# A change to a kernel

A Trainium2 kernel in raw Bass. Each change is traced through the code before it is run; then its result is given, and at the end why.

## The inputs

From the reference program:

~~~python
D_MODEL = 1024
BATCH = 1
SEQ = 128
DEPTH = 2
DEC_BATCH = 1
DEC_SEQ = 256
PAST_LEN = 128
GRID_W = 64
N_ATTN_LAYERS = (DEPTH + 1) // 2
N_FOURIER_LAYERS = DEPTH // 2
HEAD_DIM = 64
ATTN_WIDTH = D_MODEL // 2
N_HEADS = ATTN_WIDTH // HEAD_DIM
N_KV_HEADS = N_HEADS // 4
KV_GROUPS = N_HEADS // N_KV_HEADS
KV_WIDTH = N_KV_HEADS * HEAD_DIM
WINDOW = 128
Q_BLOCK = 128
POOL_WINDOWS = (2, 4, 8, 16)
POOL_GROUPS = len(POOL_WINDOWS)
POOL_WIDTH = D_MODEL // 2
POOL_GROUP_DIM = POOL_WIDTH // POOL_GROUPS
MIX_IN_A = ATTN_WIDTH + 2 * KV_WIDTH + POOL_WIDTH
MIX_OUT_A = ATTN_WIDTH + POOL_WIDTH
FOURIER_GROUPS = 4
FOURIER_WIDTH = D_MODEL
FOURIER_GROUP_DIM = FOURIER_WIDTH // FOURIER_GROUPS
N_EXPERT_GROUPS = 4
EXPERTS_PER_GROUP = 4
N_EXPERTS = N_EXPERT_GROUPS * EXPERTS_PER_GROUP
TOP_K = 2
D_EXPERT = D_MODEL // 2
ROPE_THETA = 10000.0
EPS = 1e-6
NEG = -1e30
kernel_name = "hybrid_dit_window_pool_fourier_hmoe_step"
~~~

The reference program's inputs, by name, type and shape:

~~~text
x_prompt: float32 [1, 128, 1024]
x_sample: float32 [1, 256, 1024]
cache_k: float32 [1, 1, 128, 2, 64]
cache_v: float32 [1, 1, 128, 2, 64]
c: float32 [1, 1024]
c_ctx: float32 [1024]
ada_w: float32 [2, 1024, 6144]
ada_b: float32 [2, 6144]
norm_mix: float32 [2, 1024]
norm_ffn: float32 [2, 1024]
a_w_in: float32 [1, 1024, 1280]
a_q_norm: float32 [1, 64]
a_k_norm: float32 [1, 64]
a_sink: float32 [1, 8]
pool_w: float32 [1, 4, 128, 128]
pool_scale: float32 [1, 512]
a_w_out: float32 [1, 1024, 1024]
f_w_in: float32 [1, 1024, 1024]
f_w_out: float32 [1, 1024, 1024]
router_g_w: float32 [2, 1024, 4]
router_g_b: float32 [2, 4]
router_e_w: float32 [2, 1024, 16]
router_e_b: float32 [2, 16]
moe_w1: float32 [2, 16, 1024, 512]
moe_w3: float32 [2, 16, 1024, 512]
moe_w2: float32 [2, 16, 512, 1024]
~~~

## The kernel

This version passes the check below. Parts that the changes do not touch are left out, as marked.

~~~python
from contextlib import ExitStack
import concourse.bass as bass
from concourse import mybir
import numpy as np
F32 = mybir.dt.float32
F32R = mybir.dt.float32r
BF16 = mybir.dt.bfloat16
I32 = mybir.dt.int32
ALU = mybir.AluOpType
ACT = mybir.ActivationFunctionType
AX = mybir.AxisListType
P = 128
D = 1024
KT = D // P
L = 2
SEQ = 128
DEC = 256
TOK = SEQ + DEC
NT = TOK // P
PAST = 128
# ... lines 21 to 36 left out
FG = 4
FD = D // FG
HALF = 512
BLK = 64
PAIRS = 2 * TOK
NPAIR = NE // 2
# ... lines 43 to 45 left out
END_PARTS = [(0, HALF), (HALF, HALF + HALF // 2), (HALF + HALF // 2, D)]
# ... lines 47 to 52 left out
NS = 7
SLOT = KT * HALF
ADA_C = 6 * D // HALF
W_IN_COLS = [512, 256, 512]
ADA = [(0, n) for n in range(10)] + [(1, n) for n in (0, 1, 2, 3, 6, 7, 8, 9)] + [(0, 10), (0, 11)] + \
      [(1, n) for n in (4, 5, 10, 11)]
GATE_CHUNKS = (4, 5, 10, 11)
JOINED_BANK = 6
# ... lines 61 to 71 stand in the diff
    p = np.arange(P)
# ... lines 73 to 79 stand in the diff
    out["row_low"], out["row_sign"] = low, 1 - 2 * low
    rows = {
        "iota": np.arange(QUAD),
# ... lines 83 to 86 left out
        "first": BLK * np.arange(NE),
# ... lines 88 to 119 left out
FH = FD // 2
# ... lines 121 to 148 left out
    at, out = 0, {}
# ... lines 150 to 158 left out
        self.banks, self.at, self.filled = banks, 0, 0
        self.emptied = {"act": 0, "dve": 0}
        self.last = {}
# ... lines 162 to 166 left out
        before = None
# ... lines 168 to 172 left out
        self.last[bank] = key
# ... lines 174 to 185 left out
    def add(self, key, who, bank=None):
        self.fill(key, who, bank)
        self.empty(key)
# ... lines 189 to 191 left out
        self.at = 0
        self.last = {}
def plan():
    t = Turns(list(range(7)))
    marks, of_gather = {}, {}
    def ada_product(n):
        if n not in LAST_OF:
            t.add(("ada", n), "dve" if n in GATES else "act")
            return
        last = LAST_OF[n]
        if n == FIRST_OF[n]:
            t.fill(("ada", last), "act", bank=JOINED_BANK, whole=False)
        if n < last:
            t.part(("ada", n), ("ada", last))
        else:
            t.whole(("ada", last))
            t.empty(("ada", last))
    def ada_read(n):
        if ADA[n][1] in GATE_CHUNKS:
            for k in range(2):
                t.add(("gate", n, k), "act")
        else:
            t.add(("adaT", n), "dve")
    def ada(n0, n1):
        for n in range(n0, n1):
            ada_product(n)
            if n > n0:
                ada_read(n - 1)
        ada_read(n1 - 1)
# ... lines 221 to 223 left out
                step(("norm", s, t_, q), "dve" if q else "act")
    def project(l):
# ... lines 226 to 231 stand in the diff
        ada_product(LAST_GATE[l])
        for h in range(2):
            t.fill(("tokens", l, 0, h), "dve")
        norm(2 * l + 1, 2)
        for h in range(2):
            t.empty(("tokens", l, 0, h))
# ... lines 238 to 240 left out
    def route(l):
# ... lines 242 to 244 left out
        first = t.next_bank(0)
# ... lines 246 to 297 left out
    t.at = 1
# ... lines 299 to 311 left out
    ada_read(5)
# ... lines 313 to 315 left out
    def scores(i, half):
        for n in range(4 * half, 4 * half + 4):
            t.add(("score", i, n), "dve")
    def values(i, half):
        for n in range(4 * half, 4 * half + 4):
            t.add(("PT", i, n), "act")
        if half:
            t.add(("oT", i), "dve", bank=7)
    scores(0, 0)
    scores(0, 1)
    ada_product(7)
    ada_product(8)
    scores(1, 0)
    ada_product(9)
    values(0, 0)
    scores(1, 1)
    ada_read(9)
    ada_product(10)
# ... lines 334 to 352 stand in the diff
    marks[0] = dict(t.emptied)
    t.all_free()
    t.fill(("ada", 21), "dve")
# ... lines 356 to 363 left out
    t.empty(("ada", 21))
# ... lines 365 to 375 left out
    for g in range(FG):
# ... lines 377 to 382 left out
    project(1)
# ... lines 384 to 386 left out
def build(nc, x_prompt, x_sample, cache_k, cache_v, ada_w,
          a_w_in, a_q_norm, a_k_norm, a_sink, pool_w, a_w_out, f_w_in, f_w_out,
          router_g_w, router_g_b, router_e_w, router_e_b, moe_w1, moe_w3, moe_w2,
          row_in, const, att_const, four_const, y_prompt, y_sample, new_k, new_v):
    turn, marks, of_gather = plan()
    ada_items = [ada_w[l, n] for l, n in ADA]
    w_in_items, at = [], 0
    for n in W_IN_COLS:
# ... lines 395 to 413 stand in the diff
    R_MIX, R_FFN, R_CCTX, R_C, R_PS = 0, L * KT, 2 * L * KT, 2 * L * KT + KT, 2 * L * KT + 2 * KT
    N_ROWS = R_PS + NPG
    N_BROWS = L * 6 * KT
    ctx = ExitStack()
    with ctx:
# ... lines 419 to 421 left out
        start, end = {}, [slab_at]
        def sb(name, shape, dt=F32):
            start[name] = end[0]
            n = int(np.prod(shape[1:])) * (2 if dt == BF16 else 4)
            end[0] += (n + 31) // 32 * 32
            assert end[0] <= slab_at + slab, (name, end[0] - slab_at - slab)
            return nc.alloc_sbuf_tensor_at(name, shape, dt, offset=start[name])
        def sb_over(name, shape, dt, of, skip=0):
            return nc.alloc_sbuf_tensor_at(name, shape, dt, offset=start[of] + 4 * skip)
        def sem(name):
            return ctx.enter_context(nc.semaphore(name))
        ring = sb("ring", [P, NS, SLOT])
        x = sb("x", [P, NT, D])
        h = sb("h", [P, NT, D])
        T = sb("T", [P, KT, TOK])
        Z = sb("Z", [P, 7424])
        gate_b = sb("gate_b", [P, 2, D])
        special = sb("special", [P, max(N_ATT, N_FOUR)])
        cst = sb("cst", [P, N_CONST])
        before_bf, ones_bf = (sb(f"{k}_bf", [P, P], BF16)[:, :] for k in ("before", "ones"))
        Ms = sb("Ms", [P, NT + 1, NE], BF16)
        ada_row = sb("ada_row", [P, 2, HALF])
        rows = sb("rows", [N_ROWS, P])
        rows_silu = sb("rows_silu", [N_ROWS, P])
        brows = sb("brows", [N_BROWS, P])
# ... lines 447 to 452 stand in the diff
        sink_in = sb("sink_in", [P, NH])
        sink = sb("sink", [P, NH])
        qk_gain = sb("qk_gain", [P, 2, HD])
        pool_ws = sb("pool_ws", [P, NPG, P])
        ckT_in = sb("ckT_in", [P, KVW])
        cv = sb("cv", [P, KVW])
        stat = sb("stat", [P, 2, NT])
        first_squares = sb("first_squares", [P, 2, NT])
        z = Z[:, 0:NT * ZW].rearrange("p (t n) -> p t n", t=NT)
        at = NT * ZW
        qT = Z[:, at:at + 4 * TOK].rearrange("p (c n) -> p c n", c=4)
        at += 4 * TOK
        kT = Z[:, at:at + TOK + PAST]
        at += TOK + PAST
        PT = Z[:, at:at + 4 * TOK].rearrange("p (b n) -> p b n", b=4)
        at += 4 * TOK
        small = sb("small", [P, 160])
        ssq, rsq = small[:, 96:126], small[:, 128:158]
        PC = sb("PC", [P, NH, P])
        pooled = PC[:, 0:6, :].rearrange("p a n -> p (a n)").rearrange("p (b n) -> p b n", b=2)
        assert at <= 7424
        zeros = Z[:, at - P - HALF:at]
# ... lines 475 to 492 left out
        VW = 2 * FH + 1
        def times(half, row):
            out = []
            for at, n, first in ((0, SEQ, 0), (CTX_T, DEC, SEQ)):
                out.append((half[:, at:at + n // 2 + 1], row[:, first:first + n // 2 + 1], False))
# ... lines 498 to 503 stand in the diff
            at += n
            return Z[:, at - n:at]
        at = 0
# ... lines 507 to 521 left out
        h_high.append(sb_over("h_high3", [P, D - HIGH_SPLIT], F32R, "Z", high_at))
# ... lines 523 to 575 left out
        def con(name, n=None):
            a, w = CONST[name]
            return cst[:, a:a + w]
# ... lines 579 to 584 left out
        ident = con("ident")
        banks = [ctx.enter_context(nc.psum_tensor(f"bank{i}", [P, HALF], F32)) for i in range(8)]
# ... lines 587 to 591 left out
        arrived = [sem(f"arrived{i}") for i in range(NS)]
        arrived_late = [sem(f"arrived_late{i}") for i in range(NS)]
# ... lines 594 to 599 left out
        full = sem("full")
        act_emptied = sem("act_emptied")
        dve_emptied = sem("dve_emptied")
# ... lines 603 to 608 stand in the diff
        gate_high = sem("gate_high")
        h_high_out = sem("h_high_out")
# ... lines 611 to 659 left out
        def in_halves(n):
# ... lines 661 to 663 left out
            return NS <= 6 * p + m < 3 * 6 or p == NPAIR - 1
        def late_count(n):
            return 16 * sum(in_halves(i) for i in range(n % NS, n + 1, NS))
        def last_use(n, half=1):
            if expert_item(n):
                l, p, m = expert_item(n)
                if m < 4:
                    return pairs[l]["up_full" if half else "up_half"], 2 * p + m // 2 + 1
# ... lines 672 to 686 stand in the diff
            bank, n, who, k, before = turn[key]
            taken[who] += 1
            assert k == taken[who], "an engine empties its banks in the plan's order"
            e.wait_ge(full, n)
# ... lines 691 to 701 left out
        def _(sp):
            def weights(n, src):
                if n >= NS:
                    sp.wait_ge(*last_use(n - NS))
                sp.dma_start(ring[:, n % NS, 0:src.shape[1]], src).then_inc(arrived[n % NS], 16)
# ... lines 707 to 723 left out
            def z_part(j):
                w = KT * W_IN_COLS[0] // 4
                landed = z_weights[j] if j < 3 else arrived[N_WIN[0]]
                sp.dma_start(ring[:, N_WIN[0], w * j:w * (j + 1)], w_in_items[0][:, w * j:w * (j + 1)]).then_inc(landed, 16)
            sp.dma_start(ring[:, 0, 0:SLOT // 2], before0[0][:, 0:SLOT // 2]).then_inc(ada_first, 16)
            sp.dma_start(ring[:, 0, SLOT // 2:], before0[0][:, SLOT // 2:]).then_inc(arrived[0], 16)
# ... lines 730 to 744 left out
            for l in range(L):
                n0, s, o = n_exp[l], pairs[l], overs[l]
# ... lines 747 to 749 left out
                def expert_words(e, k, w, half, a, b, landed=None):
                    n = n0 + k
                    sp.wait_ge(*last_use(n - NS, half))
                    if landed is None:
                        landed = (arrived, arrived_late)[half][n % NS]
                    sp.dma_start(ring[:, n % NS, a:b], w[l, e, :, a:b]).then_inc(landed, 16)
# ... lines 756 to 774 left out
                with sp.If(blocks > 0):
                    with sp.Fori(0, NOV) as j:
                        with sp.If(j < blocks):
# ... lines 778 to 780 left out
                            for m, w in enumerate((moe_w1, moe_w3, moe_w2)):
                                sp.dma_start(ring[:, m, :], w[l, bass.ds(ex, 1), :, :].rearrange("a p n -> p (a n)"))\
# ... lines 783 to 794 left out
            for i in range(NT):
                store_tokens(sp, i, 0, HALF, i + 1)
            for i in (0, 2):
                store_tokens(sp, i, HALF, D, 2 * NT + i + 1)
            sp.wait_ge(out_done, 16 * 2 * NT)
# ... lines 800 to 805 stand in the diff
            gp.wait_ge(kv_out_ready, 1)
            gp.dma_start(new_k[0, 0].rearrange("s h d -> s (h d)"), qk[:, 0, AW:QKW]).then_inc(kv_out_done, 16)
            gp.dma_start(new_v[0, 0].rearrange("s h d -> s (h d)"), z[:, 0, AW + KVW:AW + 2 * KVW]).then_inc(kv_out_done, 16)
        @block.scalar
        def _(act):
# ... lines 811 to 813 left out
            def rms(s, t):
# ... lines 815 to 820 left out
                act.activation(stat[:, 1, t:t + 1], stat[:, 0, t:t + 1], ACT.Sqrt, scale=1.0 / D, bias=con("eps"))\
                   .then_inc(rms_ready, 1)
            def ada_product(n):
                if LAST_OF.get(n, n) != n:
                    return
                i = READ_ONCE.index(n)
                if i >= 2:
                    act.wait_ge(full, read_turn(READ_ONCE[i - 2])[1])
                if n in GATES:
                    bank, filled = turn[("ada", n)][0:2]
                    act.wait_ge(full, filled)
                    act.activation(gate_row[:, ROW_OF[n], :], banks[bank][:, :], ACT.Identity, scale=con("row_sign"))\
                       .then_inc(gate_high, 1)
                    return
                b = stage_bank(("ada", n), act)
                emptied_inc(act.activation(ada_row[:, ROW_OF[n], :], b[:, :], ACT.Copy))
            def ada_read(n):
                l, cc = ADA[n]
                if cc in GATE_CHUNKS:
                    s = 2 * l + (cc >= 10)
                    if s > 0:
                        act.wait_ge(x_ready, NT * s)
                    for k in range(2):
                        b = stage_bank(("gate", n, k), act)
                        emptied_inc(act.activation(gate_b[:, k, HALF * (cc % 2):HALF * (cc % 2 + 1)], b[:, :], ACT.Copy))
            def ada(n0, n1):
# ... lines 847 to 860 left out
            def first_affine(j, t):
                key = ("norm", 0, t, j // 2)
                act.wait_ge(affine_ready, j + 1)
                act.wait_ge(full, turn[key][1])
# ... lines 865 to 882 left out
            def high_part(l, i):
                for hh in range(2):
                    key = ("tokens", l, i, hh)
                    act.wait_ge(full, turn[key][1])
# ... lines 887 to 922 left out
            act.wait_ge(dve_emptied, turn[("z", 1, 2)][3])
            act.wait_ge(act_emptied, turn[("z", 1, 1)][3])
            act.activation(sq[:, :, :], z[:, :, 0:QKW], ACT.Square).then_inc(qk_squares, 1)
            act.wait_ge(qk_sums, 1)
            act.activation(rsq, ssq, ACT.Sqrt, scale=1.0 / HD, bias=con("eps")).then_inc(qk_rms_ready, 1)
# ... lines 928 to 930 left out
            for g in range(NPG + 1):
                if g < NPG:
                    b = stage_bank(("pool", g), act)
                    if g >= 2:
                        act.wait_ge(full, turn[("pooled", g - 2)][1])
# ... lines 936 to 941 left out
            ada_read(4)
            ada_read(5)
            b = stage_bank("kT", act)
            emptied_inc(act.activation(kT, b[:, 0:TOK + PAST], ACT.Copy))
            for cc in range(NH // 2):
                b = stage_bank(("qT", cc), act)
                emptied_inc(act.activation(qT[:, cc, :], b[:, 0:TOK], ACT.Copy))
# ... lines 949 to 952 left out
            exps(1, 0)
            turned(0, 1)
# ... lines 955 to 965 stand in the diff
                    act.wait_ge(s["up_full"], 2 * p + 1)
                    act.activation(sil, psA[:, :], ACT.Silu).then_inc(s["silu_out"], 1)
# ... lines 968 to 978 left out
                def down_high(s, p, w):
                    for hh in range(2):
                        high_part_of(s, p, w, hh, HALF * hh, HALF * (hh + 1))
                def squares_of_first_half(i):
                    act.wait_ge(s["back_out"], (NPAIR - 1) * 2 * NT + i + 1)
                    act.activation(h[:, i, 0:HALF], x[:, i, 0:HALF], ACT.Square, accum_out=first_squares[:, 0, i:i + 1])
# ... lines 985 to 1014 left out
            for l in range(L):
                if l == 1:
# ... lines 1017 to 1029 left out
                    ada_read(20)
                    ada_read(21)
                    for g in range(FG):
                        b = stage_bank(("uT", 2 * g + 1), act)
                        emptied_inc(act.activation(uT[:, 2 * g + 1, :], b[:, 0:TOK], ACT.Copy))
                    for g in range(FG):
                        for i in range(NT):
                            if turn[("v", i, g)][2] == "act":
                                b = stage_bank(("v", i, g), act)
                                emptied_inc(act.activation(v[:, i, g, :], b[:, 0:VW], ACT.Copy))
                    middle = banks[turn["fM"][0]]
                    def middle_out(g):
                        act.wait_ge(dve_emptied, turn[("fT", 2 * g)][3])
# ... lines 1043 to 1045 left out
                    for g in range(FG):
                        b = stage_bank(("fT", 2 * g + 1), act)
                        emptied_inc(act.activation(uT[:, 2 * g + 1, 0:CTX_T + LAT_T], b[:, 0:CTX_T + LAT_T], ACT.Copy))
                        if g > 0:
                            middle_out(g - 1)
# ... lines 1051 to 1056 stand in the diff
                b = stage_bank(("logits", l), act)
                emptied_inc(act.activation(lrow, b[:, 0:TOK], ACT.Identity, bias=router_b[:, l:l + 1]))
                high_part(l, 2)
# ... lines 1060 to 1064 left out
                ada_read(n)
                ada_read(n + 1)
# ... lines 1067 to 1072 left out
            store_tokens(act, 1, HALF, D, 2 * NT + 2)
        @block.vector
        def _(dve):
            def settle():
                dve.drain()
# ... lines 1078 to 1081 left out
            def norm(s, t):
# ... lines 1083 to 1085 left out
                dve.tensor_scalar(h[:, t, :], x[:, t, :], stat[:, 0, t:t + 1], None, ALU.mult).then_inc(normed, 1)
# ... lines 1087 to 1095 left out
            def first_affine(j, t):
                key = ("norm", 0, t, j // 2)
                dve.wait_ge(full, turn[key][1])
# ... lines 1099 to 1106 left out
            def ada_read(n):
                l, cc = ADA[n]
                if cc in GATE_CHUNKS:
                    return
                b = stage_bank(("adaT", n), dve)
                f = cc // 6
                if n in LAST_OF:
                    k0, nk = 0, KT
                    src = b[:, :].rearrange("p (s q j r) -> p s j r q", s=4, q=4, r=4)[:, :, 0:4, 0:2, :]
                    m = mcol[:, l, f]
                    out = m.rearrange("p (s a) v c -> p s (a v) c", s=4)
                else:
                    k0, nk = 2 * (cc % 6), 2
                    src = b[:, :].rearrange("p (s q r) -> p s r q", s=4, q=4)[:, :, 0:2, :]
                    m = mcol[:, l, f, k0:k0 + 2]
                    out = m.rearrange("p k v c -> p (k v) c")
                emptied_inc(dve.tensor_reduce(out, src, AX.X, ALU.add))
                settle()
                bias = bcol[:, (6 * l + 3 * f) * KT:(6 * l + 3 * f + 2) * KT].rearrange("p (v k) -> p k v", v=2)
                dve.tensor_tensor(m, m, bias[:, k0:k0 + nk, :].unsqueeze(3).to_broadcast([P, nk, 2, 2]), ALU.add)
                settle()
                at = (R_MIX, R_FFN)[f] + l * KT + k0
                gain = colv[:, at:at + nk].unsqueeze(2).to_broadcast([P, nk, 2])
                dve.scalar_tensor_tensor(m[:, :, 1, :], m[:, :, 1, :], 1.0, gain, ALU.add, ALU.mult).then_inc(affine_ready, 1)
                settle()
            def ada(n0, n1):
                for n in range(n0, n1):
                    ada_read(n)
            def gate_parts(n):
                dve.wait_ge(gate_high, GATES.index(n) + 1)
                b = stage_bank(("ada", n), dve)
                row = gate_row[:, ROW_OF[n], :]
                emptied_inc(dve.scalar_tensor_tensor(row, b[:, :], con("row_low"), row, ALU.mult, ALU.add))
            def low_part(l, i):
                for hh in range(2):
                    dve.wait_ge(h_high_out, 2 * NT * l + 2 * i + hh + 1)
                    b = stage_bank(("tokens", l, i, hh), dve)
# ... lines 1144 to 1149 stand in the diff
                    for i in range(NT):
                        b = stage_bank(("out", l, hh, i), dve)
                        cs = slice(HALF * hh, HALF * (hh + 1))
                        n = NT * hh + i
                        gated = scratch[:, HALF * (n % 2):HALF * (n % 2 + 1)]
                        emptied_inc(dve.tensor_tensor(gated, b[:, :], gate_b[:, min(i, 1), cs], ALU.mult))
                        settle()
                        last = dve.tensor_tensor(x[:, i, cs], x[:, i, cs], gated, ALU.add)
                        if hh == 1:
                            last.then_inc(x_ready, 1)
# ... lines 1160 to 1165 stand in the diff
            def add_reduce(out, in_):
                return dve.tensor_reduce(out, in_, AX.X, ALU.add)
            descending = con("desc")[:, 0:NG].unsqueeze(1)
            g6 = G12.rearrange("p a t -> p (a t)")
            def one_hot(s, w):
                for t in range(NT):
                    dve.tensor_scalar(S1[:, t, 0:w], con("iota")[:, 0:w], G12[:, 0, t:t + 1], None, ALU.is_equal)
                    settle()
                    dve.scalar_tensor_tensor(Sel[:, t, 0:w], con("iota")[:, 0:w], G12[:, 1, t:t + 1],
                                             S1[:, t, 0:w], ALU.is_equal, ALU.add).then_inc(s["sel_ready"], 1)
            def weighted(s, w):
                for t in range(NT):
                    dve.tensor_scalar(CT[:, t, 0:w], con("iota")[:, 0:w], G12[:, 1, t:t + 1], c12[:, 1, t:t + 1],
                                      ALU.is_equal, ALU.mult)
                settle()
                for t in range(NT):
                    last = dve.scalar_tensor_tensor(CT[:, t, 0:w], S1[:, t, 0:w], c12[:, 0, t:t + 1],
                                                    CT[:, t, 0:w], ALU.mult, ALU.add)
# ... lines 1184 to 1240 left out
                dve.tensor_tensor(G, rank, bc(con("first").unsqueeze(1), NT, NE), ALU.add)
# ... lines 1242 to 1287 left out
            def moe(l):
# ... lines 1289 to 1293 left out
                def hidden(s, p):
                    dve.wait_ge(s["silu_out"], p + 1)
                    dve.wait_ge(s["up_full"], 2 * p + 2)
                    dve.tensor_tensor(a_s, sil, psH[:, :], ALU.mult).then_inc(s["prod_out"], 1)
# ... lines 1298 to 1352 left out
                dve.wait_ge(act_emptied, turn[("gate", LAST_GATE[l] + 1, 1)][3])
# ... lines 1354 to 1358 left out
                with dve.If(blocks > 0):
                    add_back(o, 0, 3 * psK)
                    with dve.Fori(0, NOV) as j:
                        with dve.If(j < blocks):
# ... lines 1363 to 1370 left out
                            dve.tensor_tensor(a_s, sil, psH[:, :], ALU.mult).then_inc(o["prod_out"], 1)
# ... lines 1372 to 1403 left out
            for k, r in enumerate((R_CCTX, R_C)):
                twice = cond[:, :, COND_AT:COND_AT + 4].rearrange("p k (d c) -> p k d c", d=2)[:, :, :, k]
# ... lines 1406 to 1410 left out
            ada_read(0)
# ... lines 1412 to 1415 left out
            for j in range(1, 4):
                ada_read(j)
                first_affine(j, 0)
                first_affine(j, 2)
            for cc in range(len(W_IN_COLS)):
                for i in range(NT):
                    if turn[("z", cc, i)][2] == "dve":
                        b = stage_bank(("z", cc, i), dve)
                        w, a = W_IN_COLS[cc], sum(W_IN_COLS[:cc])
# ... lines 1425 to 1431 stand in the diff
            dve.wait_ge(qk_squares, 1)
            dve.tensor_reduce(ssq, sq[:, :, :].rearrange("p t (h d) -> p (t h) d", d=HD), AX.X, ALU.add)\
               .then_inc(qk_sums, 1)
# ... lines 1435 to 1439 left out
            dve.tensor_tensor(zq, zq, bc(rq, NT, NQK, HD), ALU.mult)
            settle()
            for i in range(NT):
                dve.tensor_tensor(qk[:, i, 0:AW].rearrange("p (c k d) -> p k c d", k=NKV, d=HD),
                                  z[:, i, 0:AW].rearrange("p (k c d) -> p k c d", k=NKV, d=HD),
                                  bc(qk_gain[:, 0, :].unsqueeze(1).unsqueeze(1), NKV, NH // NKV, HD), ALU.mult)
            kz = zq[:, :, NH:NQK]
            dve.tensor_tensor(qk[:, :, AW:QKW].rearrange("p t (h d) -> p t h d", d=HD), kz,
                              bc(qk_gain[:, 1, :].unsqueeze(1).unsqueeze(1), NT, NKV, HD), ALU.mult)\
# ... lines 1449 to 1468 left out
            def scores(i, half):
                w = SEQ if i == 0 else TOK
                a, e = 4 * half, 4 * half + 4
                for n in range(a, e):
                    b = stage_bank(("score", i, n), dve)
                    out = heads(i, n, n + 1)[:, 0, :]
                    if i == 0:
                        emptied_inc(dve.tensor_scalar(out, b[:, 0:w], HD ** -0.5, None, ALU.mult))
                    else:
                        m = att("mask")[:, (i - 1) * TOK:i * TOK]
                        emptied_inc(dve.scalar_tensor_tensor(out, b[:, 0:w], HD ** -0.5, m, ALU.mult, ALU.add))
                settle()
                mx, nmx, den, es = stats(i, half)
                if (i, half) == (2, 1):
                    dve.tensor_reduce(mx[:, 0:2], heads(i, 4, 6), AX.X, ALU.max)
                    dve.tensor_reduce(mx[:, 2:4], heads(i, 6, 8), AX.X, ALU.max)
                else:
                    dve.tensor_reduce(mx, heads(i, a, e), AX.X, ALU.max)
                settle()
                dve.tensor_tensor(mx, mx, sink[:, a:e], ALU.max)
                settle()
                dve.tensor_scalar(nmx, mx, -1.0, None, ALU.mult)
                dve.tensor_tensor(es, sink[:, a:e], mx, ALU.subtract).then_inc(p_max, 1)
            def normalize(i, half):
# ... lines 1493 to 1499 left out
                for n in range(4):
                    pr = heads(i, 4 * half + n, 4 * half + n + 1)[:, 0, 0:w]
                    last = dve.tensor_scalar(pr, pr, den[:, n:n + 1], None, ALU.mult)
# ... lines 1503 to 1506 left out
            scores(0, 0)
            scores(0, 1)
            normalize(0, 0)
            dve.wait_ge(kv_out_done, 32)
            scores(1, 0)
            normalize(0, 1)
            scores(1, 1)
            ada_read(9)
            normalize(1, 0)
            attended(0)
# ... lines 1517 to 1528 stand in the diff
            affine(2, 0)
            norm(2, 2)
# ... lines 1531 to 1533 left out
            def halves_apart(key, g, out, op0, op1):
                b = stage_bank((key, 2 * g), dve)
                dve.wait_ge(act_emptied, turn[(key, 2 * g + 1)][3])
# ... lines 1537 to 1544 stand in the diff
                        b = stage_bank(("v", i, g), dve)
                        emptied_inc(dve.tensor_copy(v[:, i, g, :], b[:, 0:VW]))
            for g in range(FG):
                b = stage_bank(("fT", 2 * g), dve)
                dve.wait_ge(act_emptied, turn[("fT", 2 * g + 1)][3])
# ... lines 1550 to 1558 left out
        def _(pe):
            def begin(key):
                bank, n, who, k, before = turn[key]
                if before is not None:
                    pe.wait_ge(emptied[before[0]], before[1])
                return banks[bank]
            def done_by(*keys):
                for key in keys:
                    pe.wait_ge(emptied[turn[key][2]], turn[key][3])
            def item(n, w=HALF):
                pe.wait_ge(arrived[n % NS], 16 * (n // NS + 1))
                return ring[:, n % NS, 0:KT * w].rearrange("p (k n) -> p k n", k=KT)
            def ada_product(n):
                l, cc = ADA[n]
                if n == 0:
                    pe.wait_ge(ada_first, 16)
                    w = ring[:, 0, :].rearrange("p (k n) -> p k n", k=KT)
                else:
                    w = item(ada_at(n))
                first, ending = FIRST_OF.get(n, n), LAST_OF.get(n, n)
                b = begin(("ada", ending)) if n == first else banks[JOINED_BANK]
                gate = cc in GATE_CHUNKS
                at = COND_AT - 4 * (n - first)
                for k in range(KT):
                    q = k % 4
                    if (n, k) == (0, KT // 2):
                        norm_part(0, 0)
                        item(0)
                    last = pe.matmul(b[32 * q:32 * q + 32, :], cond[:, k, at:at + 32], w[:, k, :],
                                     start=(k < 4 and n == first), stop=(k >= 4 and n == ending and not gate),
                                     skip_group_check=True)
                if gate:
                    for q in range(4):
                        r = (l * ADA_C + cc) * 4 + q
                        last = pe.matmul(b[32 * q:32 * q + 32, q * P:(q + 1) * P],
                                         ident[0:N_BROWS, r:r + 1].to_broadcast([N_BROWS, 32]), brows[:, :],
                                         start=False, stop=True, skip_group_check=True)
                last.then_inc(full, 1)
            def gate_read(n, k):
                b = begin(("gate", n, k))
                pe.matmul(b[:, :], spread[:, k, :], gate_row[:, ROW_OF[n], :], start=True, stop=True).then_inc(full, 1)
            def ada_read(n):
                done_by(("ada", n))
                row = ada_row[:, ROW_OF[n], :]
                if ADA[n][1] in GATE_CHUNKS:
                    for k in range(2):
                        gate_read(n, k)
                else:
                    b = begin(("adaT", n))
                    for q in range(4):
                        last = pe.transpose(b[:, q * P:(q + 1) * P], row[:, q * P:(q + 1) * P], ident)
                    last.then_inc(full, 1)
            def ada(n0, n1):
                for n in range(n0, n1):
                    ada_product(n)
                    if n > n0:
                        ada_read(n - 1)
                ada_read(n1 - 1)
            def norm(s, *tiles):
                for t in tiles:
                    pe.wait_ge(normed, NT * s + t + 1)
                    for q in range(2):
                        b = begin(("norm", s, t, q))
                        for k in range(4):
                            j = 4 * q + k
                            last = pe.transpose(b[:, k * P:(k + 1) * P], h[:, t, j * P:(j + 1) * P], ident)
# ... lines 1625 to 1633 stand in the diff
                            done_by(("oT", i), ("pooled", NPG - 1))
                        for k in range(KT):
                            if l == 1 and (hh, i) == (0, 0):
                                if k % 2 == 0:
                                    done_by(("fT", k))
                                else:
# ... lines 1640 to 1645 stand in the diff
                ada_product(LAST_GATE[l])
                tokens(l, 0)
                norm(2 * l + 1, 2)
            def tokens(l, t):
                normed_cols(2 * l + 1, t)
                for hh in range(2):
                    tokens_half(l, t, hh)
            def tokens_half(l, t, hh):
                b = begin(("tokens", l, t, hh))
                for q in range(4):
                    last = pe.transpose(b[:, q * P:(q + 1) * P], T[:, 4 * hh + q, t * P:(t + 1) * P], ident)
                last.then_inc(full, 1)
            def route(l):
                pe.wait_ge(params_in, loads[params_in])
                logits = begin(("logits", l))
# ... lines 1661 to 1669 left out
                last.then_inc(full, 1)
# ... lines 1671 to 1675 left out
                last.then_inc(full, 1)
# ... lines 1677 to 1691 left out
                last.then_inc(full, 1)
# ... lines 1693 to 1701 left out
            def moe(l):
                s, o = pairs[l], overs[l]
                n0 = n_exp[l]
                for who, k in of_gather[l]:
                    pe.wait_ge(emptied[who], k)
                def first_gather():
                    def products(step, t, part):
                        for k in range(2):
                            j = 2 * step + k
                            rows_ = (high(t, j * P, (j + 1) * P), h_low[:, t, j * P:(j + 1) * P])[part]
                            last = pe.matmul(psX[step][:, k * QUAD:(k + 1) * QUAD], rows_, Sel[:, t, 0:QUAD],
                                             start=(t + part + k == 0), stop=(t == NT - 1 and part == 1),
                                             skip_group_check=True)
                        return last
                    for t in range(NT):
                        pe.wait_ge(s["sel_ready"], t + 1)
                        for part in range(2):
                            if (t, part) == (NT - 1, 1):
                                for early in range(2):
                                    products(1, 0, early)
                                pe.wait_ge(dve_emptied, turn[("tokens", l, NT - 1, 1)][3])
# ... lines 1723 to 1779 left out
                def back(s, n, b, w, bank):
                    hh = n % 2
                    back_columns(s, n // 2, HALF * hh, HALF * (hh + 1), b, w, bank)
                def pair(p):
                    q, half, b = p // 2, p % 2, p % 2
                    first, last, late = p == 0, p == NPAIR - 1, p >= NPAIR - 2
                    added = (p - 1) * (2 * NT)
                    def arrive(k, half):
                        for n in (n0 + 6 * p + k, n0 + 6 * p + k + 1):
                            if half:
                                if in_halves(n):
                                    pe.wait_ge(arrived_late[n % NS], late_count(n))
                            else:
                                pe.wait_ge(arrived[n % NS], 16 * (n // NS + 1))
# ... lines 1794 to 1954 left out
            pe.transpose(b[:, 2 * P:2 * P + N_ROWS], rows_silu[:, :], ident[0:N_ROWS, 0:N_ROWS]).then_inc(full, 1)
# ... lines 1956 to 1958 left out
            def norm_part(i, q):
# ... lines 1960 to 1963 left out
                last.then_inc(full, 1)
            def z_part(j, i, ks=(0, 1)):
# ... lines 1966 to 1977 left out
                if j == 3:
                    last.then_inc(full, 1)
# ... lines 1980 to 2006 left out
            for cc in range(1, len(W_IN_COLS)):
                wd = W_IN_COLS[cc]
                w = item(N_WIN[cc], wd)
                for i in range(NT):
# ... lines 2011 to 2013 left out
                    last.then_inc(full, 1)
            pe.wait_ge(params_in, loads[params_in])
            U0 = AW + 2 * KVW
            def pooled_map(g):
                done_by(("pool", g))
                b = begin(("pooled", g))
                pe.matmul(b[:, 0:TOK], pool_ws[:, g, :], pooled[:, g % 2, :], start=True, stop=True).then_inc(full, 1)
# ... lines 2021 to 2023 left out
            for g in range(NPG):
# ... lines 2025 to 2031 left out
                last.then_inc(full, 1)
# ... lines 2033 to 2043 left out
            pe.transpose(b[:, TOK:TOK + PAST], ckT_in[:, :], ident).then_inc(full, 1)
            for cc in range(NH // 2):
# ... lines 2046 to 2048 left out
                last.then_inc(full, 1)
            done_by("kT")
            def scores(i, half):
                for n in range(4 * half, 4 * half + 4):
                    cc, kv = n // 2, n % 2
                    if (i, kv) == (0, 0):
                        done_by(("qT", cc))
                    b = begin(("score", i, n))
                    rows_ = slice(HD * kv, HD * (kv + 1))
                    q = qT[rows_, cc, i * P:(i + 1) * P]
                    keys = kT[rows_, 0:SEQ] if i == 0 else kT[rows_, SEQ:TOK + PAST]
                    pe.matmul(b[:, 0:keys.shape[1]], q, keys, start=True, stop=True).then_inc(full, 1)
            def values(i, half):
                pe.wait_ge(p_ready, 2 * i + half + 1)
                keys = [0] if i == 0 else [1, 2, NT]
                ob = begin(("oT", i))
                def turn_head(n):
                    b = begin(("PT", i, n))
                    for k in range(len(keys)):
                        last = pe.transpose(b[:, k * P:(k + 1) * P], heads(i, n, n + 1)[:, 0, k * P:(k + 1) * P], ident)
                    last.then_inc(full, 1)
                def products(n):
                    done_by(("PT", i, n + 1))
                    for k, kt in enumerate(keys):
                        for kv in range(NKV):
                            vals = cv[:, HD * kv:HD * (kv + 1)] if kt == NT else \
                                z[:, kt, AW + KVW + HD * kv:AW + KVW + HD * (kv + 1)]
                            out = ob[HD * kv:HD * (kv + 1), (n // 2) * P:(n // 2 + 1) * P]
                            last = pe.matmul(out, vals, PT[:, (n + kv) % 4, k * P:(k + 1) * P],
                                             start=(k == 0), stop=(k == len(keys) - 1), skip_group_check=True)
                    last.then_inc(pv_done, 1)
                a = 4 * half
                for n in range(a, a + 4):
                    turn_head(n)
                products(a)
                products(a + 2)
                if half:
                    pe.drain().then_inc(full, 1)
            scores(0, 0)
            scores(0, 1)
            ada_product(7)
            ada_product(8)
            scores(1, 0)
            ada_product(9)
            values(0, 0)
            scores(1, 1)
            ada_read(9)
            ada_product(10)
# ... lines 2097 to 2122 stand in the diff
                        for t in range(NT):
                            if t == 1:
                                norm(2, 2)
                            if t == NT - 1:
                                ada_read(20)
# ... lines 2128 to 2131 left out
                        last.then_inc(full, 1)
                        ada_read(21)
# ... lines 2134 to 2136 left out
                    last.then_inc(full, 1)
            pe.wait_ge(special_in, 32)
            for g in range(FG):
                done_by(("uT", 2 * g))
                for i in range(NT):
                    b = begin(("v", i, g))
                    sums, differences = (uT[:, 2 * g + n, i * P:(i + 1) * P] for n in range(2))
                    pe.matmul(b[:, 0:FH + 1], sums, four("sums"), start=True, stop=False, skip_group_check=True)
                    pe.matmul(b[:, 1 + FH // 2:1 + FH], differences, four("odd"), start=False, stop=True, skip_group_check=True)
                    pe.matmul(b[:, 1 + FH:VW], differences, four("sines"), start=True, stop=True).then_inc(full, 1)
# ... lines 2147 to 2158 left out
            last.then_inc(full, 1)
            for g in range(FG):
                along_tokens(begin(("fT", 2 * g)), g, 1, 1 + FH, 0).then_inc(full, 1)
                along_tokens(begin(("fT", 2 * g + 1)), g, 1 + FH, VW, 1).then_inc(full, 1)
# ... lines 2163 to 2182 left out
        out, at = [], 0
# ... lines 2184 to 2213 left out
~~~

## The check

Each version is built for the chip and then run in the instruction-level simulator with its race detector on. The run must end, and the outputs must be finite and agree with the reference within bounds. A version can fail by a data race, a semaphore race, a deadlock, NaN or inf, wrong values, a read of memory that it has not written, or a refusal by the build. The simulator fills memory that was never written with NaN and refuses most reads of bytes that still belong to an earlier tile.

## Change 1, to the kernel above

~~~diff
--- before.py
+++ after.py
@@ -61,11 +61,14 @@
 MIX_GATE = [ADA.index((l, 4)) for l in range(L)]
 LAST_GATE = [ADA.index((l, 10)) for l in range(L)]
 GATES = [n for n in range(len(ADA)) if ADA[n][1] in GATE_CHUNKS]
-JOINED = [range(n, n + 4) for n in (6, 10, 14)]
+JOINED = [range(n, n + 4) for n in (6, 10)]
+SUMMED = range(14, 18)
 FIRST_OF = {n: g[0] for g in JOINED for n in g}
-LAST_OF = {n: g[-1] for g in JOINED for n in g}
+LAST_OF = {n: g[-1] for g in [*JOINED, SUMMED] for n in g}
 COND_AT = 12
-READ_ONCE = [n for n in range(len(ADA)) if LAST_OF.get(n, n) == n]
+PICK_AT = 16
+ADA_TURN = [*range(14), 18, 19, 20, 21, *SUMMED, 22, 23]
+READ_ONCE = [n for n in ADA_TURN if LAST_OF.get(n, n) == n]
 ROW_OF = {n: i % 2 for i, n in enumerate(READ_ONCE)}
 def constant_columns():
     out = {}
@@ -73,7 +76,6 @@
     out["ident"] = np.eye(P)
     out["eps"], out["unused"] = np.full((P, 1), EPS), np.zeros((P, 7))
     out["before"] = (p[:, None] < p[None, :]).astype(float)
-    out["ones"] = np.ones((P, P))
     for n in range(2):
         out[f"spread{n}"] = np.tile(((p[:, None] % 32 == n) | (p[:, None] % 32 == n + 2)).astype(float), (1, P))
     low = ((p % 32 == 2) | (p % 32 == 3)).astype(float)[:, None]
@@ -226,6 +228,10 @@
         for hh in range(2):
             for i in range(NT):
                 t.add(("out", l, hh, i), "dve")
+                if (l, hh, i) == (1, 0, NT - 1):
+                    t.add(("ada", SUMMED[-1]), "act")
+                if (l, hh, i) == (1, 1, 0):
+                    ada_read(SUMMED[-1])
                 if (hh, i) == (1, 1):
                     norm(2 * l + 1, 0)
         norm(2 * l + 1, 1)
@@ -334,19 +340,14 @@
     values(0, 1)
     scores(2, 0)
     ada_product(11)
+    values(1, 0)
+    scores(2, 1)
     ada_product(12)
-    values(1, 0)
+    values(1, 1)
     ada_product(13)
-    scores(2, 1)
+    values(2, 0)
     ada_read(13)
-    ada_product(14)
-    ada_product(15)
-    values(1, 1)
-    ada_product(16)
-    values(2, 0)
-    ada_product(17)
     values(2, 1)
-    ada_read(17)
     t.banks = list(range(7))
     project(0)
     route(0)
@@ -395,19 +396,24 @@
         w_in_items.append(a_w_in[:, at * KT:(at + n) * KT])
         at += n
     halves = lambda w: [w[0], w[1]]
-    before0 = ada_items[0:1] + w_in_items[0:1] + ada_items[1:4] + w_in_items[1:] + ada_items[4:18] + halves(a_w_out) + ada_items[18:21]
-    before1 = ada_items[21:22] + halves(f_w_in) + halves(f_w_out) + ada_items[22:24]
+    before0 = ada_items[0:1] + w_in_items[0:1] + ada_items[1:4] + w_in_items[1:] + ada_items[4:14] + halves(a_w_out) + ada_items[18:21]
+    f_in, f_out = halves(f_w_in), halves(f_w_out)
+    before1 = [ada_items[21], f_in[0], ada_items[14], f_in[1], ada_items[15], ada_items[16], f_out[0], ada_items[17], f_out[1],
+               ada_items[22], ada_items[23]]
     N_EXP0 = len(before0)
     N_MIX1 = N_EXP0 + 3 * NE
     N_EXP1 = N_MIX1 + len(before1)
     n_exp = [N_EXP0, N_EXP1]
     N_WIN = [1, 5, 6]
-    N_WOUT = 4 + 3 + 14
-    N_FIN = N_MIX1 + 1
-    N_FOUT = N_FIN + 2
+    N_WOUT = [4 + 3 + 10, 4 + 3 + 11]
+    N_FIN = [N_MIX1 + 1, N_MIX1 + 3]
+    N_FOUT = [N_MIX1 + 6, N_MIX1 + 8]
+    SECOND = {21: 0, 14: 2, 15: 4, 16: 5, 17: 7, 22: 9, 23: 10}
     def ada_at(n):
         start = 0
-        for end, at in ((1, 0), (4, 2), (18, 4 + 3), (21, N_WOUT + 2), (22, N_MIX1), (24, N_FOUT + 2)):
+        if n in SECOND:
+            return N_MIX1 + SECOND[n]
+        for end, at in ((1, 0), (4, 2), (18, 4 + 3), (21, N_WOUT[1] + 1)):
             if n < end:
                 return at + n - start
             start = end
@@ -447,6 +453,7 @@
         colv = sb("colv", [P, N_ROWS])
         bcol = sb("bcol", [P, N_BROWS])
         cond = sb("cond", [P, KT, COND_AT + 32])
+        pick = sb("pick", [P, PICK_AT + 32])
         mcol = sb("mcol", [P, L, 2, KT, 2, 2])
         router_w = sb("router_w", [P, L, KT, 32])
         router_b = sb("router_b", [P, L])
@@ -498,6 +505,8 @@
                 out.append((half[:, at + 1:at + n // 2], row[:, first + n - 1:first + n // 2:-1], True))
             return out
         v = Z[:, 0:NT * FG * VW].rearrange("p (t g n) -> p t g n", t=NT, g=FG)
+        sums_at = NT * FG * VW
+        ada_sums = Z[:, sums_at:sums_at + 8 * HALF].rearrange("p (j c n) -> p j c n", j=4, c=2)
         at = 0
         def zone(n):
             nonlocal at
@@ -603,6 +612,7 @@
         emptied = {"act": act_emptied, "dve": dve_emptied}
         cond_rows = sem("cond_rows")
         cond_ready = sem("cond_ready")
+        summed = sem("summed")
         cols_ready = sem("cols_ready")
         zeroed = sem("zeroed")
         zeros_ready = sem("zeros_ready")
@@ -672,15 +682,15 @@
                 return pairs[l]["down_full"], 2 * p + half + 1 + (p == NPAIR - 1 and half)
             for m in range(len(ADA)):
                 if ada_at(m) == n:
-                    return full, turn[("ada", m)][1]
+                    return (summed, SUMMED.index(m) + 1) if m in SUMMED else (full, turn[("ada", m)][1])
             for c, m in enumerate(N_WIN):
                 if m == n:
                     return full, turn[("z", c, NT - 1)][1]
             for first, keys in ((N_WOUT, [("out", 0, c, NT - 1) for c in range(2)]),
                                 (N_FIN, [("uT", 4 * c + 3) for c in range(2)]),
                                 (N_FOUT, [("out", 1, c, NT - 1) for c in range(2)])):
-                if first <= n < first + len(keys):
-                    return full, turn[keys[n - first]][1]
+                if n in first:
+                    return full, turn[keys[first.index(n)]][1]
         def read_turn(n):
             return turn[("gate", n, 1) if ADA[n][1] in GATE_CHUNKS else ("adaT", n)]
         def stage_bank(key, e):
@@ -800,6 +810,9 @@
             sp.wait_ge(kv_out_done, 32)
         @block.gpsimd
         def _(gp):
+            gp.memset(pick[:, 0:PICK_AT], 0.0)
+            gp.memset(pick[:, PICK_AT:PICK_AT + 1], 1.0)
+            gp.memset(pick[:, PICK_AT + 1:], 0.0)
             gp.memset(router_w[:, :, :, :], 0.0)
             gp.memset(router_b[:, :], 0.0)
             gp.memset(cond[:, :, :], 0.0).then_inc(zeroed, 1)
@@ -955,11 +968,10 @@
             exps(1, 1)
             turned(1, 0)
             exps(2, 0)
-            ada_product(13)
             turned(1, 1)
             exps(2, 1)
+            ada_product(13)
             turned(2, 0)
-            ada_product(17)
             turned(2, 1)
             def moe(l):
                 def silu(s, p):
@@ -1051,6 +1063,8 @@
                     stage_bank("fM", act)
                     middle_out(FG - 1)
                     emptied_inc(act.drain())
+                if l == 1:
+                    ada_product(SUMMED[-1])
                 norm_ffn_act(l)
                 high_part(l, 1)
                 act.wait_ge(params_in, loads[params_in])
@@ -1144,6 +1158,23 @@
                     for a, e in high_pieces(i, hh):
                         last = dve.tensor_tensor(h_low[:, i, a:e], b[:, a - HALF * hh:e - HALF * hh], high(i, a, e), ALU.subtract)
                     emptied_inc(last)
+            weighting = [(j, k) for j in range(len(SUMMED)) for k in range(KT)]
+            def weigh(n):
+                for j, k in weighting[0:n]:
+                    at = ada_at(SUMMED[j])
+                    if k == 0:
+                        dve.wait_ge(arrived[at % NS], 16 * (at // NS + 1))
+                    w = ring[:, at % NS, HALF * k:HALF * (k + 1)]
+                    for c in range(2):
+                        by = cond[:, k, COND_AT + c:COND_AT + c + 1]
+                        if k == 0:
+                            last = dve.tensor_scalar(ada_sums[:, j, c, :], w, by, None, ALU.mult)
+                        else:
+                            last = dve.scalar_tensor_tensor(ada_sums[:, j, c, :], w, by, ada_sums[:, j, c, :], ALU.mult, ALU.add)
+                    if k == KT - 1:
+                        last.then_inc(summed, 1)
+                    settle()
+                del weighting[0:n]
             def gated_add(l):
                 dve.wait_ge(act_emptied, turn[("gate", MIX_GATE[l] + 1, 1)][3])
                 for hh in range(2):
@@ -1160,6 +1191,10 @@
                             if i > 0:
                                 affine(2 * l + 1, i - 1)
                             norm(2 * l + 1, i)
+                        if (l, hh) == (1, 0):
+                            weigh((4, 2, 0)[i])
+                        if (l, hh, i) == (1, 1, 0):
+                            ada_read(SUMMED[-1])
                 gate_parts(LAST_GATE[l])
                 affine(2 * l + 1, NT - 1)
                 low_part(l, 0)
@@ -1425,7 +1460,7 @@
                         emptied_inc(dve.tensor_copy(z[:, i, a:a + w], b[:, 0:w]))
             dve.wait_ge(const_in, 16)
             dve.tensor_copy(before_bf, con("before"))
-            dve.tensor_copy(ones_bf, con("ones"))
+            dve.memset(ones_bf, 1.0)
             dve.tensor_copy(spread.rearrange("p k n -> p (k n)"), cst[:, CONST["spread0"][0]:CONST["spread0"][0] + 2 * P])
             dve.wait_ge(params_in, loads[params_in])
             dve.tensor_copy(sink[:, :].rearrange("p (c k) -> p k c", k=NKV), sink_in[:, :].rearrange("p (k c) -> p k c", k=NKV))
@@ -1517,12 +1552,11 @@
             scores(2, 0)
             normalize(1, 1)
             scores(2, 1)
-            ada_read(13)
             normalize(2, 0)
             attended(1)
+            ada_read(13)
             normalize(2, 1)
             attended(2)
-            ada_read(17)
             gated_add(0)
             route(0)
             moe(0)
@@ -1537,8 +1571,11 @@
                 dve.tensor_tensor(out[:, 2 * g, :], b[:, 0:TOK], out[:, 2 * g + 1, :], op0)
                 settle()
                 emptied_inc(dve.tensor_tensor(out[:, 2 * g + 1, :], b[:, 0:TOK], out[:, 2 * g + 1, :], op1))
+            weigh(5)
             for g in range(FG):
                 halves_apart("uT", g, uT, ALU.add, ALU.subtract)
+                if g < FG - 1:
+                    weigh(6)
             for g in range(FG):
                 for i in range(NT):
                     if turn[("v", i, g)][2] == "dve":
@@ -1625,9 +1662,18 @@
                         last.then_inc(full, 1)
             def normed_cols(s, t=NT - 1):
                 done_by(("norm", s, t, 0), ("norm", s, t, 1))
-            def project(l, n0):
+            def summed_rows():
+                pe.wait_ge(summed, len(SUMMED))
+                b = begin(("ada", SUMMED[-1]))
+                for c in range(2):
+                    for j in range(len(SUMMED)):
+                        at = PICK_AT - (4 * j + c)
+                        last = pe.matmul(b[32 * j:32 * j + 32, :], pick[:, at:at + 32], ada_sums[:, j, c, :],
+                                         start=(c == 0), stop=(c == 1), skip_group_check=True)
+                last.then_inc(full, 1)
+            def project(l, ns):
                 for hh in range(2):
-                    w = item(n0 + hh)
+                    w = item(ns[hh])
                     for i in range(NT):
                         b = begin(("out", l, hh, i))
                         if l == 0 and hh == 0:
@@ -1640,6 +1686,10 @@
                                     pe.wait_ge(middle_out_done, k // 2 + 1)
                             last = pe.matmul(b[:, :], T[:, k, i * P:(i + 1) * P], w[:, k, :], start=(k == 0), stop=(k == KT - 1))
                         last.then_inc(full, 1)
+                        if (l, hh, i) == (1, 0, NT - 1):
+                            summed_rows()
+                        if (l, hh, i) == (1, 1, 0):
+                            ada_read(SUMMED[-1])
                         if (hh, i) == (1, 1):
                             norm(2 * l + 1, 0)
                 norm(2 * l + 1, 1)
@@ -2097,26 +2147,21 @@
             values(0, 1)
             scores(2, 0)
             ada_product(11)
+            values(1, 0)
+            scores(2, 1)
             ada_product(12)
-            values(1, 0)
+            values(1, 1)
             ada_product(13)
-            scores(2, 1)
+            values(2, 0)
             ada_read(13)
-            ada_product(14)
-            ada_product(15)
-            values(1, 1)
-            ada_product(16)
-            values(2, 0)
-            ada_product(17)
             values(2, 1)
-            ada_read(17)
             project(0, N_WOUT)
             route(0)
             moe(0)
             ada_product(21)
             norm(2, 0, 1)
             for cc in range(2):
-                w = item(N_FIN + cc)
+                w = item(N_FIN[cc])
                 for q in range(4):
                     b = begin(("uT", 4 * cc + q))
                     if cc == 0 and q == 0:
~~~

### Trace

1. The hunks, in order.
   - Constants: `JOINED` loses 14..17, which become `SUMMED`; `ADA_TURN`, `READ_ONCE` and `ROW_OF` are re-ordered. The "ones" constant column block goes.
   - `plan()`: `project` gains a fill of ("ada", 17) and a read of it; the attention section loses products 14..17.
   - Ring items: `before0` shrinks, `before1` grows; `N_WOUT`, `N_FIN`, `N_FOUT` become lists; `SECOND` is added.
   - New SBUF: `pick` and `ada_sums` (a view of Z). New semaphore: `summed`. `last_use` uses it.
   - GpSimd: three memsets of `pick`.
   - ScalarE: `ada_product(13)` moves, and `ada_product(17)` moves to layer 1.
   - VectorE: `weigh` is added and called from `gated_add` and around `halves_apart`; `ones_bf` becomes a memset; `ada_read` calls move.
   - TensorE: `summed_rows` and its call in `project`; attention is re-ordered.

2. Indices. ADA[14..17] is (1,6), (1,7), (1,8), (1,9). `READ_ONCE` is 0..5, 9, 13, 18, 19, 20, 21, 17, 22, 23, so 17 has position 12 and row 0. ScalarE's `ada_product(17)` waits for `read_turn(20)`, the previous user of row 0. Item 23 then waits for ("adaT", 17). Row reuse agrees with the new order.

3. Ring numbers. `before0` has 1+1+3+2+10+2+3 = 22 items. `ada_at(4)` = 7, `ada_at(13)` = 16, `N_WOUT` = [17, 18], `ada_at(18)` = 19, `ada_at(20)` = 21. With 3 * 16 expert items, `N_MIX1` = 70. `before1` has 11 items, so `N_EXP1` = 81, as before (26 + 48 + 7). Items 72, 74, 75 and 77 are ada 14..17, matching `SECOND` values 2, 4, 5, 7. `N_FIN` = [71, 73] and `N_FOUT` = [76, 78] match the list too. The arrival target for item 72 is 16 * 11 on slot 2, the same formula as `item`. How the overflow loads share slots 0..2 with this shifted numbering stands partly in left-out lines.

4. Could the ring itself form a cycle? Item 77 (ada 17) waits `last_use(70)`, which is the `full` turn of ada 21. Item 79 waits `last_use(72)` = (`summed`, 1). Item 81 waits (`summed`, 2). Item 77 precedes these on the queue, and ada 21 is consumed before the Fourier input projection finishes. The data for all four weights can arrive without `summed` having advanced. That closes the load side.

5. Space. `ada_sums` starts at 3 * 4 * 257 = 3084 and takes 4096, ending at 7180, within Z's 7424 elements. `pick` adds 48 * 4 = 192 bytes a partition; dropping "ones" frees 512 if `cst` shrinks with the table. Space is no concern. Whether `scratch` or `uT` overlaps Z is in left-out lines.

6. `pick` contents and shapes. GpSimd writes columns 0..15 as 0, column 16 as 1, and 17..47 as 0. `at = PICK_AT - (4 * j + c)` runs from 16 down to 16 - 13 = 3; the slice 3:35 is inside 48. The one lands in relative column 4j + c, so row 32j + 4j + c receives the partition sum. The VectorE reader sums over q with (q j r), picking 4j + r with zero rows elsewhere, so the layout agrees. Start flags: c = 0 starts on each quadrant 32j for all four j, then c = 1 adds. The Trainium skill's PSUM page says the clearing is per bank and written quadrant, so the quadrants do not disturb each other.

7. Turn order in `project(1)`. Plan: out(1,0,2), ada 17, out(1,1,0), adaT 17, out(1,1,1), norm(3,0). TensorE issues `summed_rows()` after out(1,0,2) and `ada_read(17)` after out(1,1,0), the same order. VectorE empties out(1,1,0), then adaT 17, then out(1,1,1). The counts agree.

8. Who satisfies `pe.wait_ge(summed, len(SUMMED))`? It needs 4. The only increment is `if k == KT - 1: last.then_inc(summed, 1)` inside `weigh`, so the loop must reach (j, k) = (3, 7). `weighting` has 4 * 8 = 32 entries, and `weigh(n)` processes the first n and deletes them.

9. Counting the calls.
   - `weigh(5)` before the uT loop: entries 0..4, j = 0, k = 0..4.
   - `for g in range(FG)` with FG = 4 and `if g < FG - 1: weigh(6)`: three calls, 18 entries. After g = 0 the total is 11, with `summed` = 1; after g = 1 it is 17, with `summed` = 2; after g = 2 it is 23, the last entry being j = 2, k = 6.
   - `gated_add(1)`, hh = 0: `weigh((4, 2, 0)[i])` for i = 0, 1, 2. i = 0 takes 23..26: entry 23 is (2, 7), so `summed` = 3, then (3, 0), (3, 1), (3, 2). i = 1 takes (3, 3) and (3, 4). i = 2 takes none.
   The total is 5 + 18 + 6 = 29, not 32. Entries (3, 5), (3, 6) and (3, 7) remain.

10. Could another call supply the last three? `weigh` is a new name, so an unaltered left-out line cannot call it, and the diff has only these three call sites. `if (l, hh) == (1, 0)` sits in the i loop, with NT = (128 + 256) / 128 = 3 trips. `gated_add` takes hh = 0 once for l = 1. `KT` = 1024 / 128 = 8, and `SUMMED` is range(14, 18), four items. `summed` stops at 3.

11. Consequence. TensorE stands at `wait_ge(summed, 4)` after out(1,0,2). It never issues out(1,1,0). VectorE then waits on `full` for out(1,1,0). ScalarE waits on `full` for ("ada", 17). SP's item 84 waits `last_use(77)` = (`summed`, 4). No engine left can raise the semaphore.

12. Remaining places. `tensor_scalar` and `scalar_tensor_tensor` in `weigh` take a `[P, 1]` scalar from `cond` and SBUF tensors all starting at partition 0, which is legal on VectorE. A drain follows each pair, ordering the accumulation from k to k + 1. The removed "ones" column is replaced by `dve.memset(ones_bf, 1.0)`, with the same values.

13. Weighing. Slot numbering, row parity, turn order and matrix layout agree where printed; overlaps in left-out lines stay open. The short count is certain on every schedule: 29 of 32 weighted products leave `summed` at 3 against a wait for 4. The forecast is a hang in layer 1's output projection.

Verdict before the run: it deadlocks (chance of passing: 3 in 100).

### Result

The version deadlocked.

~~~text
DeadlockException: Deadlock detected!
simulate(): machine quiescent with 9 timeline(s) still parked — deadlock:
  The program has branches, so an instruction said to be still to come may never run.
  Core 0: SP is stuck at I-379 (DMACopy, kernel.py:716): summed (Sem130) is 3 and must be >= 4. Everything found on this core that adds to it has run; DVE I-2459 (TensorScalarPtr, kernel.py:1173) is the last in program order.
  Core 0: PE is stuck at I-5360 (EventSemaphore, just before kernel.py:1671): summed (Sem130) is 3 and must be >= 4. Everything found on this core that adds to it has run; DVE I-2459 (TensorScalarPtr, kernel.py:1173) is the last in program order.
  Core 0: PL is stuck at I-6697 (EventSemaphore, just after kernel.py:821): barrier_Pool_Activation_PE_DVE_SP_gather (Sem96) is 0 and must be >= 4. SP I-6694 (Drain, just after kernel.py:710) would add 1, but comes 96 instructions after I-379, where SP is stuck; 3 more instructions would add to it.
  Core 0: DVE is stuck at I-2486 (TensorTensor, kernel.py:1186): full (Sem125) is 175 and must be >= 177. PE I-5368 (Matmult, kernel.py:1671) would add 1, but comes 8 instructions after I-5360, where PE is stuck; 25 more instructions would add to it.
  Core 0: ACT is stuck at I-1126 (Activation, kernel.py:849): full (Sem125) is 175 and must be >= 176. PE I-5368 (Matmult, kernel.py:1671) would add 1, but comes 8 instructions after I-5360, where PE is stuck; 25 more instructions would add to it.
~~~

## Trying a fix

Steps 8 to 11 found it: `summed` is 3 and must be >= 4, for PE in `summed_rows` and SP's reload. A repair owes three more entries; the tuple in `gated_add(1)` is chosen because `SUMMED` row 3 already starts there, so no row is written earlier.

~~~diff
--- before.py
+++ after.py
@@ -1193,5 +1193,5 @@
                             norm(2 * l + 1, i)
                         if (l, hh) == (1, 0):
-                            weigh((4, 2, 0)[i])
+                            weigh((4, 2, 3)[i])
                         if (l, hh, i) == (1, 1, 0):
                             ada_read(SUMMED[-1])
~~~

The calls now take 5 + 18 + 9 = 32 entries, so the last one, (3, 7), raises `summed` to 4. The added entries follow out(1,0,2), which TensorE issues before its wait, and item 77 has already been waited for, so no new cycle appears. What the hang hid remains open: the `pick` products, the layout read by `ada_read(17)`, later ring loads, and overlaps in Z that left-out lines decide. These look consistent where printed, so a pass is likely. Chance of passing: 88 in 100.

The patched version passed the check.

The run confirms that 5 + 18 + 9 = 32 pairs bring the fourth increment, and that what the hang hid, from the `pick` products to the later ring loads, passes the check; the patched version was not run on a chip. It cures the fault, and no wait is changed. Pairs (3, 5) to (3, 7) now follow the emptying of out(1,0,2), and `summed_rows` waits for them.

## Why change 1 failed

The rule is that the counts handed to `weigh` must add up to at least the length of `weighting`, 4 * `KT` = 32 (a slice past the end of the list takes what is left), and must do so before VectorE waits for out(1,1,0), which TensorE issues only after its wait for `summed`. This is because `summed` rises only `if k == KT - 1` and the fourth increment belongs to the last pair. Before the change TensorE formed items 14 to 17 in `ada_product`, whose loop is `for k in range(KT)`, so no hand-picked count could leave a product out. A chip would hang too: the code holds no fourth increment, and the Trainium skill's hang-debugging page lists an unsatisfiable semaphore wait as a cause of hangs (not run on a chip).

The trace in hindsight. The forecast was right. Step 9 decided it by counting the calls, and step 10 closed off any other source of pairs. Step 11 named TensorE, VectorE, ScalarE and SP, and the message has them parked on the semaphores it gave; Pool, at a barrier behind SP, is the fifth. Steps 3 and 5 left the overflow slots and the `scratch` or `uT` overlap to left-out lines; the patched version keeps this numbering and layout, so the check raises nothing against either there.

To carry over. When a change spreads a fixed list of work over several calls with hand-picked counts, add the counts over every loop trip, skipped last trips included, and check that the sum covers the list, or at least the part that the waiter's target needs, before the working engine waits for anything that the waiter issues later.
